# A change to a kernel

A Trainium2 kernel in Tile. Each change is traced through the code before it is run; then its result is given, and at the end why.

## The inputs

From the reference program:

~~~python
D_MODEL = 2048
BATCH = 1
SEQ = 256
DEPTH = 1
GRID_W = 64
MIX_W = D_MODEL
RWKV_W = MIX_W // 2
ATTN_W = MIX_W - RWKV_W
HEAD_DIM = 64
RWKV_HEADS = RWKV_W // HEAD_DIM
ATTN_Q_HEADS = ATTN_W // HEAD_DIM
ATTN_KV_HEADS = 4
KV_GROUPS = ATTN_Q_HEADS // ATTN_KV_HEADS
KV_W = ATTN_KV_HEADS * HEAD_DIM
DECAY_LORA = 96
AAA_LORA = 96
GATE_LORA = 256
GN_EPS = 64e-5
ROPE_THETA = 10000.0
ROPE_AXIS_DIM = HEAD_DIM // 2
Q_BLOCK = 128
NORM_EPS = 1e-6
PEER_HEADS = 8
PEER_KEY_DIM = 256
PEER_HALF = PEER_KEY_DIM // 2
N_KEYS = 128
N_EXPERTS = N_KEYS * N_KEYS
PEER_TOPK = 16
PEER_CHUNK = 128
RWKV_SPLITS = (RWKV_W, 2 * RWKV_W, 3 * RWKV_W,
               3 * RWKV_W + DECAY_LORA, 3 * RWKV_W + 2 * DECAY_LORA,
               3 * RWKV_W + 2 * DECAY_LORA + AAA_LORA, 3 * RWKV_W + 2 * DECAY_LORA + 2 * AAA_LORA)
RWKV_COLS = 3 * RWKV_W + 2 * DECAY_LORA + 2 * AAA_LORA + GATE_LORA
IN_SPLITS = (RWKV_COLS, RWKV_COLS + ATTN_W, RWKV_COLS + ATTN_W + KV_W)
def setup_inputs(seed: int = 0) -> dict:
    key = jax.random.key(seed)
    ks = jax.random.split(key, 32)
    L, D, C = DEPTH, D_MODEL, RWKV_W
    nrm = lambda k, shape, scale: jax.random.normal(k, shape, jnp.float32) * scale
    return {
        "x": nrm(ks[0], (BATCH, SEQ, D), 1.0),
        "w_in": nrm(ks[1], (L, D, IN_COLS), D ** -0.5),
        "mu_prev": jax.random.uniform(ks[2], (L, RWKV_COLS), jnp.float32, 0.0, 0.5),
        "mu_next": jax.random.uniform(ks[3], (L, RWKV_COLS), jnp.float32, 0.0, 0.5),
        "w0": jax.random.uniform(ks[4], (L, 2, C), jnp.float32, -6.0, -1.0),
        "w2": nrm(ks[5], (L, 2, DECAY_LORA, C), 0.5 * DECAY_LORA ** -0.5),
        "a0": nrm(ks[6], (L, 2, C), 0.1),
        "a2": nrm(ks[7], (L, 2, AAA_LORA, C), AAA_LORA ** -0.5),
        "g2": nrm(ks[8], (L, GATE_LORA, C), GATE_LORA ** -0.5),
        "k_k": 0.85 + nrm(ks[9], (L, C), 0.05),
        "k_a": 1.0 + nrm(ks[10], (L, C), 0.05),
        "r_k": nrm(ks[11], (L, RWKV_HEADS, HEAD_DIM), 0.1),
        "lnx_w": 1.0 + nrm(ks[12], (L, C), 0.02),
        "lnx_b": nrm(ks[13], (L, C), 0.01),
        "q_norm_w": 1.0 + nrm(ks[14], (L, HEAD_DIM), 0.02),
        "k_norm_w": 1.0 + nrm(ks[15], (L, HEAD_DIM), 0.02),
        "w_out": nrm(ks[16], (L, MIX_W, D), MIX_W ** -0.5),
        "norm1_w": 1.0 + nrm(ks[17], (L, D), 0.02),
        "norm2_w": 1.0 + nrm(ks[18], (L, D), 0.02),
        "w_pq": nrm(ks[19], (L, D, PEER_HEADS * PEER_KEY_DIM), D ** -0.5),
        "sub_keys": nrm(ks[20], (L, PEER_HEADS, 2, N_KEYS, PEER_HALF), PEER_HALF ** -0.5),
        "u_tab": nrm(ks[21], (L, N_EXPERTS, D), D ** -0.5),
        "v_tab": nrm(ks[22], (L, N_EXPERTS, D), 0.1),
        "normf_w": 1.0 + nrm(ks[23], (D,), 0.02),
    }
def setup_inputs(seed=0):
    import zlib
    import numpy as np
    out = dict(_drawn_inputs(seed))
    spreads = {}
    factors = {'w2': 5.91,
     'a0': 3.881,
     'k_k': 13.094,
     'k_a': 2.672,
     'lnx_w': 32.976,
     'lnx_b': 59.427,
     'q_norm_w': 8.0,
     'k_norm_w': 8.0,
     'norm1_w': 3.825,
     'norm2_w': 34.085,
     'normf_w': 8.29}
    for name, (base, spread) in spreads.items():
        noise = np.random.default_rng([zlib.crc32(name.encode()), seed]).standard_normal(out[name].shape)
        drawn = base * np.exp(spread * noise) if base else spread * noise
        out[name] = __import__('jax').numpy.asarray(drawn.astype(out[name].dtype))
    for name, factor in factors.items():
        out[name] = (out[name] * factor).astype(out[name].dtype)
    return out
~~~

## The kernel

This version passes the check below. Parts that the changes do not touch are left out, as marked.

~~~python
import numpy as np
import concourse.bass as bass
import concourse.tile as tile
from concourse import mybir
F = mybir.dt.float32
R = mybir.dt.float32r
BF = mybir.dt.bfloat16
U32 = mybir.dt.uint32
I32 = mybir.dt.int32
AF = mybir.ActivationFunctionType
OP = mybir.AluOpType
AX = mybir.AxisListType
PSUM = bass.MemoryType.PSUM
DRAM = bass.MemoryType.DRAM
PRM = {}
_o = 0
for _n, _w in (("mp", 30), ("mn", 30), ("w0", 16), ("a0", 16), ("kk", 8), ("ka", 8), ("rk", 8),
# ... lines 18 to 21 left out
CST = {}
_o = 0
for _n, _w in (("ident", 128), ("ones", 128), ("bones", 128), ("ml", 64), ("mr", 64),
               ("md", 32), ("h01", 2), ("carry", 256), ("iota", 128)):
    CST[_n] = (_o, _w)
    _o += _w
NCST = _o
RAWB = 4
# ... lines 30 to 35 stand in the diff
    def put(n, v):
        o, w = CST[n]
        c[:, o:o + w] = v.reshape(128, w)
    p = np.arange(128)
    h, l = p // 64, p % 64
    j = np.arange(64)
    put("ident", np.eye(128))
    put("ones", np.ones((128, 128)))
    put("bones", (h[:, None] == h[None]).astype(float))
    put("ml", (l[:, None] < j[None]).astype(float))
    put("mr", (l[:, None] <= j[None]).astype(float))
    put("md", -(l[:, None] % 32 < np.arange(32)[None]).astype(float))
    put("h01", np.stack([l < 32, l >= 32], 1).astype(float))
    put("carry", np.tile((np.arange(256) % 64 != 0).astype(float), (128, 1)))
    rot = np.zeros((128, 128))
    for q in range(128):
        b = q % 32
        if b < 16:
            rot[q + 16, q] = -1.0
        else:
            rot[q - 16, q] = 1.0
    swp = np.zeros((128, 128))
    swp[p, (p + 64) % 128] = 1.0
# ... lines 59 to 65 left out
    return c, np.concatenate([rot, swp, np.cos(ang), np.sin(ang)], 1).astype(np.float32)
def layout(i):
# ... lines 68 to 70 left out
    o["xT"] = np.ascontiguousarray(x.T.reshape(16, 128, 256).transpose(1, 0, 2))
# ... lines 72 to 102 left out
    l2 = np.concatenate([f("w2")[0], f("a2")[0]], 0).reshape(4, 96, 4, 256)
# ... lines 104 to 112 left out
def body(tc, a, out, dbg={}):
    nc = tc.nc
    V, S, G, T = nc.vector, nc.scalar, nc.gpsimd, nc.tensor
    open_pools = []
    def pool(name, bufs=1, space=None, side=None):
        kw = {k: v for k, v in (("space", space), ("side", side)) if v is not None}
        if space is None or space == PSUM:
            kw["reuse_waits"] = "tile"
        c = tc.tile_pool(name=name, bufs=bufs, **kw)
        p = c.__enter__()
        open_pools.append((p, c))
        return p
# ... lines 125 to 131 left out
    def mm(o, l, r, start=True, stop=True):
        T.matmul(o, l, r, start=start, stop=stop, skip_group_check=True)
    def act(o, i, f=AF.Copy, **kw):
        S.activation(o, i, f, **kw)
    def tt(e, o, x, y, op):
        e.tensor_tensor(o, x, y, op=op)
# ... lines 138 to 141 left out
    C = lambda n: cst[:, CST[n][0]:CST[n][0] + CST[n][1]]
    Pm = lambda n, j=0, w=1: prm[:, PRM[n][0] + j:PRM[n][0] + j + w]
    ident, ones, bones = C("ident"), C("ones"), C("bones")
# ... lines 145 to 148 left out
    hw0 = der[:, 30:46]
    V.tensor_scalar(hw0, Pm("w0", 0, 16), 0.5, None, op0=OP.mult)
    ha0 = der[:, 46:62]
    V.tensor_scalar(ha0, Pm("a0", 0, 16), 0.5, None, op0=OP.mult)
    ka1 = der[:, 62:70]
    V.tensor_scalar(ka1, Pm("ka", 0, 8), -1.0, 1.0, op0=OP.mult, op1=OP.add)
# ... lines 155 to 157 left out
    rstdb = const.tile([128, 256], F)
# ... lines 159 to 167 left out
    def rsqrt(pool_, o, x, n, scale, add, guard=None):
        w = pool_.tile([128, 4, n], F, name=f"rs{n}")
        v, y, q, h = (w[:, j] for j in range(4))
        V.tensor_scalar(v, x, scale, add, op0=OP.mult, op1=OP.add)
        V.tensor_scalar(h.bitcast(I32), v.bitcast(I32), 1, None, op0=OP.logical_shift_right)
# ... lines 173 to 186 left out
    def bank(tag="pr"):
        return ps.tile([128, 512], F, name=tag, bufs=NB[tag])
    def pj(w=256):
        return pp.tile([128, w], F, name="pj")
    two = lambda p: p.rearrange("p (a b) -> p a b", a=2)
    stp = pool("st2")
    todo, raws, hl = [], {}, {}
    at_ = {"load": 0, "split": 0, "use": 0}
    def load_piece():
        i = at_["load"]
        raws[i] = stp.tile([128, 8, 128], F, name="raw", bufs=RAWB)
        todo[i][0](raws[i])
        at_["load"] += 1
    def split_piece():
        i = at_["split"]
        raw = raws.pop(i)
        H = stp.tile([128, 8, 128], R, name="wH", bufs=AHEAD + 1)
        L = stp.tile([128, 8, 128], R, name="wL", bufs=AHEAD + 1)
        act(H, raw)
        tt(todo[i][2], L, raw, H.bitcast(F), OP.subtract)
        hl[i] = (H, L)
        at_["split"] += 1
    def go():
        i = at_["use"]
        while at_["load"] < min(len(todo), i + AHEAD + RAWB):
            if at_["load"] >= at_["split"] + RAWB:
                split_piece()
            load_piece()
        while at_["split"] < min(len(todo), i + AHEAD + 1):
            split_piece()
        todo[i][1](*hl.pop(i))
        at_["use"] += 1
    def from_rows(src):
        return lambda raw: nc.sync.dma_start(raw, src)
    tasks = []
    def step():
        for t in list(tasks):
            if next(t, StopIteration) is StopIteration:
                tasks.remove(t)
    xp, done, zs, sgl_, tl_ = {}, set(), {}, [], []
# ... lines 227 to 240 stand in the diff
        V.scalar_tensor_tensor(zs[:, 1:], z[:, :-1], Pm("mp", n), zs[:, 1:], op0=OP.mult, op1=OP.add)
        V.scalar_tensor_tensor(zs[:, :-1], z[:, 1:], Pm("mn", n), zs[:, :-1], op0=OP.mult, op1=OP.add)
    def ev_lora(n, p):
        if n == 24:
            tl_.append(wk.tile([128, 4, 256], F, name="tl"))
        t = tl_[0][:, n - 24] if n < 28 else sgl[:, n - 28]
        yield from shift(n, p, t)
# ... lines 248 to 253 stand in the diff
    def ev_unit(n, p):
        nm, u, i = "rkv"[n // 8], n % 8 // 2, n % 2
        if i == 0:
            zs[nm, u] = wk.tile([128, 2, 256], F, name="z" + nm, bufs=2)
# ... lines 258 to 271 stand in the diff
                for b in range(2):
                    s = slice(b * 128, (b + 1) * 128)
# ... lines 274 to 280 stand in the diff
    def out_attn(n):
        def use(H, L):
            p = pj()
            for k in range(8):
                mm3(p, H[:, k], L[:, k], yS[0][:, 8 + k, 0], yS[0][:, 8 + k, 1], k == 0, k == 7)
            tasks.append(add_out([(n, p)]))
        return from_rows(a["wout"][n, :, 8:16, :]), use, V
# ... lines 288 to 296 left out
    def out_scan(m):
        def use(H, L):
            o = []
            for i in range(2):
                p = pj()
                for k in range(4):
                    mm3(p, H[:, 4 * i + k], L[:, 4 * i + k], yS[0][:, k, 0], yS[0][:, k, 1], k == 0, k == 3)
                o.append((2 * m + i, p))
            tasks.append(add_out(o))
        return two_rows(m, 0), use, V
    sqs = {}
    def square_sum(n):
        for b in range(2):
            mm(pss[:, b:b + 1], sqs[n][:, b * 128:(b + 1) * 128], ones[:, 0:1], n + b == 3, n == 15)
    def late(m):
        def use(H, L):
            for i in range(2):
                n = 2 * m + i
                p = bank()[:, :256] if n % 2 else pj()
# ... lines 316 to 337 left out
    def query(n, c):
        def use(H, L):
# ... lines 340 to 363 left out
        w = skp.tile([128, 128], F, name="mr", bufs=2)
# ... lines 365 to 367 left out
    def up(i, j, c, eng):
        def use(H, L):
            if c == 0:
                upp[i, j] = bank() if j else pj(512)
# ... lines 372 to 378 left out
        return from_rows(a["u"][2 * i + j, :, c:c + 8, :]), use, eng
    pd = {}
    def down(g, dc, e0, eng):
        last = g == 15 and dc == 3
        def part(b, e0, H, L):
            aH, aL = aHL[g]
            t = slice(b * 128, (b + 1) * 128)
            for e in range(2):
                mm3(pd[0][b], aH[:, e0 + e, t], aL[:, e0 + e, t], H[:, e], L[:, e], e0 + e == 0, e0 + e == 7)
        def use(H, L):
            H, L = (t.rearrange("p (e a) b -> p e (a b)", e=2) for t in (H, L))
            if e0 == 0:
                pd[0] = [bank("pc") for _ in range(2)]
            if last and e0 == 4:
                pd[1] = H, L
                return
            for b in range(2):
                if last and e0 == 6:
                    part(b, 4, *pd[1])
                part(b, e0, H, L)
                if e0 == 6:
                    o = acc[:, b, dc * 512:(dc + 1) * 512]
                    tt(V, o, pd[0][b], o, OP.add)
# ... lines 402 to 414 stand in the diff
    todo += [out_scan(m) for m in range(8)]
    NO = len(todo)
    todo += [late(m) for m in range(8)]
    todo += [query(n, c) for n in range(16) for c in (0, 8)]
    ups = [(i, j, c) for i in range(64) for j in range(2) for c in (0, 8)]
    eng_of = lambda: V if len(todo) % 3 == 0 else G
    for r, (i, j, c) in enumerate(ups[:4 * NSB]):
        todo.append(up(i, j, c, V if 9 <= r < ROUTE + 68 else G))
    for g in range(16):
        for dc in range(4):
            for e0 in range(0, 8, 2):
                todo.append(down(g, dc, e0, eng_of()))
        for x in ups[4 * NSB + 16 * g:4 * NSB + 16 * g + 16]:
            todo.append(up(*x, eng_of()))
# ... lines 429 to 434 left out
    pro = pool("pro", side="right")
    xrs = [pro.tile([128, 4, 256], F, name=f"xr{c}") for c in range(4)]
    def tokens(c):
        for k in range(4):
            n = 4 * c + k
            act(xS[:, n, 0], xrs[c][:, k], AF.Copy, scale=Pm("n1", n))
            V.scalar_tensor_tensor(xS[:, n, 1], xrs[c][:, k], Pm("n1", n), xS[:, n, 0].bitcast(F),
                                   op0=OP.mult, op1=OP.subtract)
    def squares(c):
        sq = pro.tile([128, 4, 256], F, name="xq", bufs=2)
        act(sq, xrs[c], AF.Square)
# ... lines 446 to 460 stand in the diff
    rstd = const.tile([128, 2, 1], F)
# ... lines 462 to 470 stand in the diff
            mm(pss[:, b:b + 1], sms[c][:, b * 128:(b + 1) * 128], ones[:, 0:1], c + b == 0, c == 3)
    rsqrt(const, rstd[:, :, 0], pss, 2, 1.0 / 2048, 1e-6)
    go()
    psb = bank("pt")[:, :256]
    for b in range(2):
        T.transpose(psb[:, b * 128:(b + 1) * 128], rstd.to_broadcast([128, 2, 128])[:, b], ident)
    act(rstdb, psb)
    step()
# ... lines 479 to 486 stand in the diff
        p = bank(bt)[:, :8].rearrange("p (b i h) -> p b i h", b=2, i=2)
        for b in range(2):
            for i in range(2):
                mm(p[:, b, i], sq[:, i, b * 128:(b + 1) * 128], bones[:, 0:128:64], b + i == 0, True)
        rsqrt(pl, s1, p.rearrange("p b i h -> p (b i h)"), 8, scale, add, guard)
    def headspread(s2, s1, bt="pr"):
        p = two(bank(bt))
        for i in range(2):
            for b in range(2):
                T.transpose(p[:, i, b * 128:(b + 1) * 128],
                            s2[:, 4 * b + 2 * i:4 * b + 2 * i + 2].rearrange("p h n -> p (h n)"), ident)
        return p
    def widen(pl, s1, name, bufs=1):
        s2 = pl.tile([128, 8, 64], F, name=name, bufs=bufs)
        act(s2, s1[:, :, None].to_broadcast([128, 8, 64]))
        return s2
    D2 = [dr.tile([4, 128, 4, 8, 64], F, name=f"D{u}") for u in range(4)]
    DV = [dr.tile([4, 128, 4, 64], F, name=f"V{u}") for u in range(4)]
    own = [slice(0, 64), slice(64, 128)]
    oth = own[::-1]
    Ptp = [wk.tile([128, 4, 65], F, name=f"Pt{i}") for i in range(2)]
    for i in range(2):
        V.memset(Ptp[i][:, :, 0:1], 1.0)
    def rev(t, d):
        return t[:, ::-1] if d else t
    c4 = lambda t: t.rearrange("p (c n) -> p c n", n=64)
    bc4 = lambda n, s: C(n)[s, None, :].to_broadcast([C(n)[s].shape[0], 4, C(n).shape[1]])
    ALL = slice(0, 128)
    tri, pcs, kks, ksums, los = {}, {}, {}, {}, {}
    def heads_of(u):
        if u % 2 == 0:
            k = u // 2
            tri[k] = (ldp.tile([128, 32, 32], F, name="L21", bufs=2), ldp.tile([128, 32, 32], F, name="Ld"))
# ... lines 520 to 526 stand in the diff
        yield
# ... lines 528 to 537 stand in the diff
            while not ((9 + 2 * u,) in done and (u < 2 or ("P", u - 2) in done)):
# ... lines 539 to 633 stand in the diff
                V.scalar_tensor_tensor(ksum[:, i], ksum[:, i], rkh[:, 2 * u + i:2 * u + i + 1], zr[:, i],
                                       op0=OP.mult, op1=OP.mult)
            yield
            p = bank()
            mm(p, bones, ksum)
            tt(V, yb[:, 2 * u:2 * u + 2], two(p), zv, OP.mult)
            done.add(("P", u))
    f32 = lambda t: t.rearrange("p a b -> p (a b)")
    inv = {}
    def inverse(k):
        Ld = tri[k][1]
        tt(V, Ld, Ld, C("md")[:, :, None].to_broadcast([128, 32, 32]), OP.mult)
        yield
        Ts = hole(0, [128, 32, 32])
        V.transpose(f32(Ts), f32(Ld))
        yield
        tm = hole(2, [128, 1024])
        for r in range(1, 31):
            o = tm[:, :(31 - r) * r].rearrange("p (t c) -> p t c", c=r)
            tt(V, o, Ts[:, r + 1:, r:r + 1].to_broadcast([128, 31 - r, r]),
               Ts[:, r:r + 1, :r].to_broadcast([128, 31 - r, r]), OP.mult)
# ... lines 655 to 663 left out
    def merge(k):
        L21 = tri[k][0]
        T1, T2 = inv[k]
        for j, u in enumerate((2 * k, 2 * k + 1)):
            TT = hole(2, [128, 16, 64])
            g = slice(16 * j, 16 * j + 16)
            for x in range(2):
                act(TT[:, :, 32 * x:32 * x + 32], T2[:, :, g].rearrange("p t g -> p g t"), AF.Copy,
                    scale=C("h01")[:, x:x + 1])
            p = bank().rearrange("p (g n) -> p g n", n=32)
            for i in range(16):
                for h in range(2):
                    mm(p[64 * h + 32:64 * h + 64, i], L21[64 * h:64 * h + 32, 16 * j + i],
                       T1[64 * h:64 * h + 32, :, 16 * j + i])
            G1 = hole(4, [128, 16, 32])
            for h in range(2):
                s = slice(64 * h + 32, 64 * h + 64)
                act(G1[s], p[s])
            yield
            p = bank().rearrange("p (g n) -> p g n", n=32)
            for i in range(16):
                for h in range(2):
                    s = slice(64 * h + 32, 64 * h + 64)
                    mm(p[64 * h:64 * h + 32, i], G1[s, i], T2[s, :, 16 * j + i])
            for h in range(2):
                s = slice(64 * h, 64 * h + 32)
                act(TT[s, :, 32:64], p[s])
            for ch in range(4):
                nc.sync.dma_start(D2[u][:, :, ch, 7].rearrange("c p n -> p c n"), TT[:, 4 * ch:4 * ch + 4])
            yield
# ... lines 694 to 745 stand in the diff
                yield
            yield from qk_block(g, Pm("qn"))
            done.add(("qk", g))
    pes, pts, sms_, pys = {}, {}, {}, {}
    def scores(e):
        at2 = pools["at2"]
# ... lines 752 to 763 stand in the diff
        pes[e] = at2.tile([128, 2, 256], F, name="pe", bufs=2)
        for b in range(2):
            act(pes[e][:, b], p[:, b], AF.Exp, scale=0.125, bias=mx[:, b:b + 1],
                accum_out=sms_[g][:, b, hq:hq + 1])
    def turned(e):
        p = two(bank())
        pe = pes.pop(e)
        for sb in range(2):
            for b in range(2):
                T.transpose(p[:, sb, b * 128:(b + 1) * 128], pe[:, b, sb * 128:(sb + 1) * 128], ident)
        pts[e] = pools["at2"].tile([128, 2, 256], F, name="pt", bufs=2)
        act(pts[e], p)
    def values(e):
        g, hq = divmod(e, 4)
        if hq == 0:
            pys[g] = bank("pt").rearrange("p (b a n) -> p b a n", a=4, n=64)
# ... lines 780 to 794 stand in the diff
            if e > 1:
                values(e - 2)
            if 0 < e < 17:
                turned(e - 1)
            if e < 16:
                while ("qk", g) not in done:
                    yield
                scores(e)
            yield
    def attended():
        for g in range(4):
            while not (g in yA and yS):
                yield
            y = yA[g].rearrange("p b a n -> p b (a n)")
            p = two(bank())
            for j in range(2):
                for b in range(2):
                    T.transpose(p[:, j, b * 128:(b + 1) * 128], y[:, b, j * 128:(j + 1) * 128], ident)
            s = slice(8 + 2 * g, 10 + 2 * g)
            act(yS[0][:, s, 0], p)
            tt(V, yS[0][:, s, 1], p, yS[0][:, s, 0].bitcast(F), OP.subtract)
            yield
        done.add("A")
    QD = nc.scalar
    heads8 = [(j, ch, h) for j in range(2) for ch in range(4) for h in range(2)]
    p8 = lambda: bank("pc").rearrange("p (j c n) -> p j c n", j=2, c=4)
    def chunk_load(us, c):
        PK = [pools["ck"].tile([128, 4, 8, 64], F, name="PK", bufs=4) for _ in us]
        VV = pools["ck"].tile([128, 2, 4, 2, 64], F, name="VV", bufs=2)
        for j, u in enumerate(us):
            QD.dma_start(PK[j], D2[u][c])
            for h in range(2):
                QD.dma_start(VV[oth[h], j, :, h], DV[u][(c + h) % 4, oth[h]])
        return PK, VV
    def chain(k):
        us, Pc = (2 * k, 2 * k + 1), pcs[k]
        rwc = pools["rwc"]
        heads = heads8
        y = ldp.tile([128, 32, 32], F, name="L21", bufs=2)
        y = y.rearrange("p (j i a) b -> p j i (a b)", j=2, i=2).rearrange("p j i (c n) -> p j i c n", n=64)
        N = None
        nxt = chunk_load(us, 0)
        yield
        for c in range(4):
# ... lines 839 to 848 stand in the diff
                mm(pX[own[h], j, ch], PK[j][r, ch, h], VV[r, j, ch, h])
            X = rwc.tile([128, 2, 4, 64], F, name="X")
            act(X, pX)
            yield
            pY = p8()
            if c:
                for j, ch, h in heads:
                    mm(pY[own[h], j, ch], N[own[h], j, ch], PK[j][own[h], ch, 6], j + ch == 0, False)
            pU = p8()
            for j, ch, h in heads:
                mm(pU[own[h], j, ch], PK[j][own[h], ch, 7], X[own[h], j, ch])
            act(VV[own[0], :, :, 0], pU[own[0]], AF.Copy, scale=-1.0)
            V.tensor_scalar(VV[own[1], :, :, 1], pU[own[1]], -1.0, None, op0=OP.mult)
            yield
            if c < 3:
                pN = p8()
                for j, ch, h in heads:
                    mm(pN[own[h], j, ch], PK[j][:, ch, 4 + h], VV[:, j, ch, h])
                N2 = rwc.tile([128, 2, 4, 64], F, name="N", bufs=2)
                pcb = Pc[:, :, :, c:c + 1].to_broadcast([128, 2, 4, 64])
                if c:
# ... lines 870 to 875 stand in the diff
            if c < 2:
                act(yf, pY[:, :, 0:2])
                act(yw, pY[:, :, 2:4])
            else:
                tt(V, yf, pY[:, :, 0:2], yf, OP.add)
                tt(V, yw, pY[:, :, 2:4], yw, OP.add)
# ... lines 882 to 888 stand in the diff
        done.add(("C", k))
    def epilogue(u, y):
        rwc = pools["rwc"]
        j_ = u % 2
        g2 = rwc.tile([128, 2, 256], F, name=f"g2{j_}")
        nc.sync.dma_start(g2, a["g2"][u])
        p = bank("pc")
        mm(p, bones, y)
        V.scalar_tensor_tensor(y, two(p), -1.0 / 64, y, op0=OP.mult, op1=OP.add)
        q = rwc.tile([128, 2, 256], F, name="N", bufs=2)
        act(q, y, AF.Square)
        yield
        s1 = rwc.tile([128, 8], F, name=f"s1{j_}")
        headsum(rwc, q, s1, 1.0 / 64, 64e-5, bt="pc")
        s2 = widen(rwc, s1, "N", 2)
        yield
        tt(V, y, y, headspread(s2, s1, bt="pc"), OP.mult)
        for i in range(2):
            j = 2 * u + i
            act(y[:, i], y[:, i], AF.Identity, scale=Pm("lw", j), bias=Pm("lb", j))
        p = bank("pc")
        for i in range(2):
            for k in range(2):
                mm(p[:, i * 256:(i + 1) * 256], g2[:, k, i * 128:(i + 1) * 128], sgl[:, k], k == 0, k == 1)
# ... lines 913 to 918 stand in the diff
        act(yS[0][:, s, 0], y)
        tt(V, yS[0][:, s, 1], y, yS[0][:, s, 0].bitcast(F), OP.subtract)
    def chains():
        for k in range(2):
            while not (("M", k) in done and "ck" in pools):
                yield
            yield from chain(k)
    x2T = []
    x2 = lambda n: x2T[n // 4][:, n % 4]
    yS = []
    def reorder():
# ... lines 930 to 936 stand in the diff
            yield
# ... lines 938 to 944 stand in the diff
        if i == NX and not yS:
            yS.append(actp.tile([128, 16, 2, 256], R, name="xy"))
        if NX <= i < NA:
            ok = "A" in done and bool(x2T)
# ... lines 949 to 956 stand in the diff
    close(pools["ck"], pools["rwc"], pools["at2"], at, ldp, yB)
    close(yp)
    accp = pool("accp", side="right")
    hhp = pool("hhp", side="right")
    hh = hhp.tile([128, 16, 2, 256], R, name="hh")
    tk = pool("tk", side="right")
    skp = pool("skp", side="right")
    s2p = pool("s2p", side="right")
    pss = bank("pc")
# ... lines 966 to 968 left out
    for m in range(8):
        go()
# ... lines 971 to 974 left out
    rb2 = const.tile([128, 256], F, name="rstdb")
# ... lines 976 to 978 left out
    def sums(h, b):
        v, w = val[:, b, 2 * h], val[:, b, 2 * h + 1]
        cd = cds[h, b] = tk.tile([128, 80], F, name="cd", bufs=3)
        act(cd[:, 0:16], w, AF.Identity, bias=v[:, 0:1])
        for i in range(1, 8):
            act(cd[:, 8 + 8 * i:16 + 8 * i], w[:, 0:8], AF.Identity, bias=v[:, i:i + 1])
        act(cd[:, 72:80], v[:, 8:16], AF.Identity, bias=w[:, 0:1])
    def second():
        for h, b in list(cds):
            w = tk.tile([128, 80], F, name="mr2", bufs=2)
# ... lines 989 to 1018 left out
    SX.append(actp.tile([128, 16, 2, 256], F, name="xy"))
    def turn(b, c):
# ... lines 1021 to 1030 left out
        V.tensor_reduce(gs, gt, axis=AX.X, op=OP.add)
# ... lines 1032 to 1035 left out
        row, col = (tk.tile([128, 128], U32, name=n) for n in ("row", "col"))
        V.tensor_scalar(row, bx, 3, None, op0=OP.logical_shift_right)
        V.tensor_scalar(col, bx, 7, None, op0=OP.bitwise_and)
        mx, i0, g8 = (tk.tile([128, 128], F, name=n) for n in ("mx", "i0", "g8"))
        act(mx, bx, AF.Relu, bias=shift[:, 0:1])
        act(i0, row, AF.Relu, bias=shift[:, 1:2])
        act(g8, row, AF.Abs, bias=shift[:, 1:2])
        act(g8, g8, AF.Relu, bias=shift[:, 2:3], scale=-8.0)
# ... lines 1044 to 1104 left out
    for _ in parts:
# ... lines 1106 to 1160 left out
        act(fo, fo, AF.Copy, scale=rf)
# ... lines 1162 to 1217 left out
    for g in range(16):
        nxt = ready(g + 1) if g < 15 else iter(())
# ... lines 1220 to 1227 left out
        for _ in nxt:
# ... lines 1229 to 1231 left out
        if g == 10:
            for c in range(4):
                nfb.append(sp[0].tile([128, 512], F, name="S"))
# ... lines 1235 to 1250 left out
~~~

## The check

Each version is built for the chip and then run in the instruction-level simulator with its race detector on. The run must end, and the outputs must be finite and agree with the reference within bounds. A version can fail by a data race, a semaphore race, a deadlock, NaN or inf, wrong values, a read of memory that it has not written, or a refusal by the build. The simulator fills memory that was never written with NaN and refuses most reads of bytes that still belong to an earlier tile. Tile gives a tile its slot at its first write; tiles of one tag take their slots in the order in which the code first writes them, while other ready work may be reordered; a deadlock over slots is found when the kernel is built. The race detector takes semaphore waits and drains, with what follows from them, as order. Queue order serves between TensorE's matmuls and transposes, except in the row-tile case below; on another engine it does not order a compute instruction's write after an earlier compute instruction's read, whatever the distance. It also counts as data races, when nothing orders them, two engines on one PSUM bank and 32-partition quadrant, reads included; two matmuls from different row tiles of one tiling mode into one bank and quadrant; and two Pool instructions in which different Q7 cores both read or both write the same 16 partitions, the cores being counted from each operand's start partition. A wait on an engine's compute instruction covers its earlier compute instructions. Most reads of SBUF or PSUM bytes last written under another tensor's name are refused, padding included.

## Change 1, to the kernel above

~~~diff
--- before.py
+++ after.py
@@ -30,6 +30,7 @@
 NSB = 26
 AHEAD = 3
 ROUTE = 21
+IRATE = (3, 4)
 EXPC = float(np.exp(-0.5))
 def constants():
     c = np.zeros((128, NCST), np.float32)
@@ -227,14 +228,14 @@
     def x_block(n, c, evict):
         def use(H, L):
             if c == 0:
-                xp[n] = pj()
+                xp[n] = bank()[:, :256] if n == 24 else pj()
             for k in range(8):
                 mm3(xp[n], H[:, k], L[:, k], xS[:, c + k, 0], xS[:, c + k, 1], c + k == 0, c + k == 15)
             if c:
                 tasks.append(evict(n, xp.pop(n)))
         return from_rows(a["win"][n, :, c:c + 8, :]), use, V
     def shift(n, p, zs):
-        z = wk.tile([128, 256], F, name="z", bufs=2)
+        z = pools.get("at2", wk).tile([128, 256], F, name="z", bufs=2)
         tt(V, z, p, rstdb, OP.mult)
         act(zs, z, AF.Identity, scale=c0[:, n:n + 1])
         yield
@@ -248,6 +249,8 @@
         yield
         if n < 26:
             act(t, t, AF.Tanh)
+        if n == 27:
+            done.add("tl")
         elif n > 27:
             act(t, t, AF.Tanh, scale=0.5)
             G.tensor_scalar(t, t, 0.5, 0.5, op0=OP.mult, op1=OP.add)
@@ -258,14 +261,18 @@
         yield from shift(n, p, zs[nm, u][:, i])
         done.add((n,))
     def ev_attn(n, p):
-        tt(V, zA[:, (n - 30) // 2, n % 2], p, rstdb, OP.mult)
+        g = (n - 30) // 2
+        if g not in zA:
+            zA[g] = (at if g in (0, 4) else pools["at2"]).tile([128, 2, 256], F, name=f"zA{g}")
+        tt(V, zA[g][:, n % 2], p, rstdb, OP.mult)
         done.add((n,))
         yield
-    pv2 = []
+    pv2, vA, zA, pools = [], [], {}, {}
     def v_piece(c):
         def use(H, L):
             if c == 0:
                 pv2.extend(pj() for _ in range(2))
+                vA.append(at.tile([128, 2, 256], F, name="vA"))
             H, L = (t.rearrange("p (a b) n -> p a (b n)", b=2) for t in (H, L))
             for k in range(4):
                 kk_ = 4 * c + k
@@ -274,7 +281,7 @@
                     mm3(pv2[b], xS[:, kk_, 0, s], xS[:, kk_, 1, s], H[:, k], L[:, k], kk_ == 0, kk_ == 15)
             if c == 3:
                 for b in range(2):
-                    act(vA[:, b], pv2[b], AF.Identity, scale=rstd[:, b])
+                    act(vA[0][:, b], pv2[b], AF.Identity, scale=rstd[:, b])
                 done.add("V")
         return (lambda raw: nc.sync.dma_start(raw.rearrange("p (a b) n -> p a (b n)", b=2),
                                               a["wv"][:, 4 * c:4 * c + 4, :])), use, V
@@ -402,13 +409,15 @@
                     if g == 15:
                         finish(b, dc, o)
         return from_rows(a["v"][g, dc, :, e0:e0 + 2].rearrange("p e (a b) -> p (e a) b", a=4)), use, eng
-    blocks = [(n, ev_lora) for n in range(24, 30)]
+    blocks = [(8, ev_unit), (9, ev_unit)] + [(n, ev_lora) for n in range(24, 28)]
     for u in range(4):
-        blocks += [(b + 2 * u + i, ev_unit) for b in (8, 0, 16) for i in range(2)]
+        blocks += [(b + 2 * u + i, ev_unit) for b in (8, 0, 16)[u == 0:] for i in range(2)]
     blocks += [(n, ev_attn) for n in (38, 39, 30, 31)]
     todo += [x_block(n, c, ev) for n, ev in blocks for c in (0, 8)]
     todo += [v_piece(c) for c in range(4)]
+    NQ = len(todo)
     todo += [x_block(n, c, ev_attn) for n in range(32, 38) for c in (0, 8)]
+    todo += [x_block(n, c, ev_lora) for n in (28, 29) for c in (0, 8)]
     NX = len(todo)
     todo += [out_attn(n) for n in range(16)]
     NA = len(todo)
@@ -446,15 +455,16 @@
         sm = pro.tile([128, 256], F, name="xs", bufs=4)
         V.tensor_reduce(sm, sq.rearrange("p k t -> p t k"), axis=AX.X, op=OP.add)
         return sm
-    for c in range(4):
+    nc.sync.dma_start(xrs[0], a["xT"][:, 0:4, :])
+    load_piece()
+    for c in range(1, 4):
         nc.sync.dma_start(xrs[c], a["xT"][:, 4 * c:4 * c + 4, :])
-        if c == 1:
+        if c > 1:
             load_piece()
-    load_piece()
     nc.sync.dma_start(cst, a["cst"])
     tokens(0)
+    split_piece()
     tokens(1)
-    split_piece()
     tokens(2)
     split_piece()
     tokens(3)
@@ -462,9 +472,11 @@
     dr = pool("dr", 1, DRAM)
     wk = pool("wk", 1)
     go()
+    go()
     sms = [squares(0), squares(1)]
     go()
     sms += [squares(2), squares(3)]
+    go()
     pss = bank("pt")[:, 0:2]
     for c in range(4):
         for b in range(2):
@@ -479,8 +491,6 @@
     close(pro)
     ldp = pool("ldp", 1, side="right")
     at = pool("at", side="right")
-    zA = at.tile([128, 5, 2, 256], F, name="zA")
-    vA = at.tile([128, 2, 256], F, name="vA")
     go()
     step()
     def headsum(pl, sq, s1, scale, add, guard=None, bt="pr"):
@@ -520,7 +530,7 @@
             pcs[k] = ldp.tile([128, 2, 4, 4], F, name="Pc", bufs=2)
         zk = zs["k", u]
         kk = kks[u] = wk.tile([128, 2, 256], F, name="kk", bufs=2)
-        kq = wk.tile([128, 2, 256], F, name="kq")
+        kq = ksums[u] = wk.tile([128, 2, 256], F, name="ks", bufs=2)
         for i in range(2):
             act(kk[:, i], zk[:, i], AF.Copy, scale=Pm("kk", 2 * u + i))
         act(kq, kk, AF.Square)
@@ -528,10 +538,10 @@
         s1 = wk.tile([128, 8], F, name="s1")
         headsum(wk, kq, s1, 1.0, 0.0, 1e12)
         yield
-        s2 = widen(wk, s1, "kq")
+        s2 = kq.rearrange("p i t -> p (i t)").rearrange("p (g n) -> p g n", n=64)
+        act(s2, s1[:, :, None].to_broadcast([128, 8, 64]))
         yield
         tt(V, kk, kk, headspread(s2, s1), OP.mult)
-        ksums[u] = wk.tile([128, 2, 256], F, name="ks", bufs=2)
         done.add(("head", u))
     def all_heads():
         for u in range(4):
@@ -539,95 +549,115 @@
                 yield
             yield from heads_of(u)
             yield
-    def operands(u, i):
-        zk, zr, zv = (zs[n, u] for n in "krv")
-        kk, ksum, Pc = kks[u], ksums[u], pcs[u // 2][:, u % 2]
+    def operands(u, i, d):
+        zk, kk, ksum, Pc = zs["k", u], kks[u], ksums[u], pcs[u // 2][:, u % 2]
         L21, Ld = tri[u // 2]
         tl = tl_[0]
         tile_ = lambda shape, n: wk.tile(shape, F, name=f"{n}{i}")
-        for d in range(2):
-            ch = 2 * d + i
-            j = 2 * u + i
-            lo = los[u, d]
-            p = bank()
-            mm(p[:, :256], lo[:, 0, i * 128:(i + 1) * 128], tl[:96, d])
-            mm(p[:, 256:], lo[:, 1, i * 128:(i + 1) * 128], tl[:96, 2 + d])
-            sg, av, a2 = (tile_([128, 256], n) for n in ("sg", "av", "a2"))
-            act(sg, p[:, :256], AF.Tanh, scale=0.5, bias=hw0[:, d * 8 + j:d * 8 + j + 1])
-            act(av, p[:, 256:], AF.Tanh, scale=0.5, bias=ha0[:, d * 8 + j:d * 8 + j + 1])
-            G.tensor_scalar(sg, sg, 0.5, 0.5, op0=OP.mult, op1=OP.add)
-            G.tensor_scalar(av, av, 0.5, 0.5, op0=OP.mult, op1=OP.add)
-            G.tensor_scalar(a2, av, Pm("ka", j), ka1[:, j:j + 1], op0=OP.mult, op1=OP.add)
-            vp = tile_([128, 5, 64], "vp")
-            G.tensor_copy(vp[:, 1:5], c4(rev(zv[:, i], d)))
-            G.tensor_copy(vp[:, 0], c4(rev(zv[:, i], d))[:, 3])
-            yield
-            cs = tile_([128, 256], "cs")
-            V.tensor_tensor_scan(cs, C("carry"), rev(sg, d), 0.0, op0=OP.mult, op1=OP.add)
-            Pt = Ptp[i]
-            iP = tile_([128, 256], "iP")
-            act(Pt[:, :, 1:], c4(cs), AF.Exp, scale=-EXPC)
-            act(iP, cs, AF.Exp, scale=EXPC)
-            act(Pc[:, ch], Pt[:, :, 64])
-            tt(V, av, kk[:, i], av, OP.mult)
-            kd = ksum[:, i] if d == 0 else a2
-            tt(V, kd, zk[:, i], a2, OP.mult)
-            yield
-            AK = tile_([128, 4, 2, 64], "AK")
-            pk = tile_([128, 4, 7, 64], "pk")
+        ch = 2 * d + i
+        j = 2 * u + i
+        lo = los[u, d]
+        p = bank()
+        mm(p[:, :256], lo[:, 0, i * 128:(i + 1) * 128], tl[:96, d])
+        mm(p[:, 256:], lo[:, 1, i * 128:(i + 1) * 128], tl[:96, 2 + d])
+        sg, av, a2 = (tile_([128, 256], n) for n in ("sg", "av", "a2"))
+        act(sg, p[:, :256], AF.Tanh, scale=0.5, bias=hw0[:, d * 8 + j:d * 8 + j + 1])
+        act(av, p[:, 256:], AF.Tanh, scale=0.5, bias=ha0[:, d * 8 + j:d * 8 + j + 1])
+        G.tensor_scalar(sg, sg, 0.5, 0.5, op0=OP.mult, op1=OP.add)
+        G.tensor_scalar(av, av, 0.5, 0.5, op0=OP.mult, op1=OP.add)
+        G.tensor_scalar(a2, av, Pm("ka", j), ka1[:, j:j + 1], op0=OP.mult, op1=OP.add)
+        yield
+        yield
+        cs = tile_([128, 256], "cs")
+        V.tensor_tensor_scan(cs, C("carry"), rev(sg, d), 0.0, op0=OP.mult, op1=OP.add)
+        Pt = Ptp[i]
+        iP = tile_([128, 256], "iP")
+        act(Pt[:, :, 1:], c4(cs), AF.Exp, scale=-EXPC)
+        act(iP, cs, AF.Exp, scale=EXPC)
+        act(Pc[:, ch], Pt[:, :, 64])
+        tt(V, av, kk[:, i], av, OP.mult)
+        kd = ksum[:, i] if d == 0 else a2
+        tt(V, kd, zk[:, i], a2, OP.mult)
+        yield
+        yield
+        while not {(1 + 2 * u,), (17 + 2 * u,)} <= done:
+            yield
+        zr, zv = zs["r", u], zs["v", u]
+        AK = tile_([128, 4, 3, 64], "AK")
+        pk = tile_([128, 4, 7, 64], "pk")
+        tt(V, AK[:, :, 0], c4(rev(av, d)), c4(iP), OP.mult)
+        tt(V, AK[:, :, 1], c4(rev(kd, d)), c4(iP), OP.mult)
+        act(AK[own[1], :, 2], AK[own[1], :, 0])
+        tt(V, pk[:, :, 0], c4(rev(kk[:, i], d)), Pt[:, :, 0:64], OP.mult)
+        tt(V, pk[:, :, 6], c4(rev(zr[:, i], d)), Pt[:, :, 1:], OP.mult)
+        if d:
+            tt(V, ksum[:, i], ksum[:, i], kd, OP.add)
+        vp = tile_([128, 5, 64], "vp")
+        G.tensor_copy(vp[:, 1:5], c4(rev(zv[:, i], d)))
+        G.tensor_copy(vp[:, 0], c4(rev(zv[:, i], d))[:, 3])
+        half.add((u, i, d))
+        yield
+        yield
+        while turn:
+            yield
+        turn.add(1)
+        vf = vp.rearrange("p c n -> p (c n)")
+        p = bank()
+        for w in range(4):
+            T.transpose(p[:, w * 128:(w + 1) * 128], vf[:, w * 64:w * 64 + 128], ident)
+        Ah = [[AK[s, c, h:h + 2].rearrange("p a n -> p (a n)") for h, s in enumerate(own)] for c in range(4)]
+        ph = [bank("pc").rearrange("p (c n) -> p c n", c=4) for _ in own]
+        for c in range(4):
             for h, s in enumerate(own):
-                tt(V, AK[s, :, h], c4(rev(av, d))[s], c4(iP)[s], OP.mult)
-                tt(V, AK[s, :, 1 - h], c4(rev(kd, d))[s], c4(iP)[s], OP.mult)
-                tt(V, pk[s, :, h], c4(rev(kk[:, i], d))[s], Pt[s, :, 0:64], OP.mult)
-            tt(V, pk[:, :, 6], c4(rev(zr[:, i], d)), Pt[:, :, 1:], OP.mult)
-            if d:
-                tt(V, ksum[:, i], ksum[:, i], kd, OP.add)
-            yield
-            vf = vp.rearrange("p c n -> p (c n)")
-            p = bank()
-            for w in range(4):
-                T.transpose(p[:, w * 128:(w + 1) * 128], vf[:, w * 64:w * 64 + 128], ident)
-            ph = [bank("pc").rearrange("p (c n) -> p c n", c=4) for _ in own]
-            for c in range(4):
-                for h, s in enumerate(own):
-                    mm(ph[h][:, c], AK[s, c].rearrange("p a n -> p (a n)"), pk[s, c, h:7:6 - h])
-            pa = bank("pt")
-            for c in range(4):
-                T.transpose(pa[:, c * 128:(c + 1) * 128], AK[:, c].rearrange("p a n -> p (a n)"), ident)
-            p = p.rearrange("p (w h n) -> p w h n", w=4, h=2)
-            Vm = tile_([128, 4, 64], "Vm")
-            for h in range(2):
-                act(Vm[oth[h]], p[oth[h], :, h])
-            nc.sync.dma_start(DV[u][:, :, ch].rearrange("w p n -> p w n"), Vm)
-            yield
-            g = 16 * (u % 2) + 4 * ch
+                mm(ph[h][:, c], Ah[c][h], pk[s, c, 0:7:6])
+        pa = bank("pt").rearrange("p (c h n) -> p c h n", c=4, h=2)
+        for c in range(4):
             for h, s in enumerate(own):
-                p = ph[h]
-                tt(V, pk[oth[h], :, h], p[oth[h], :, 0:64], bc4("ml", oth[h]), OP.mult)
-                tt(V, pk[:, :, 2 + h], p[:, :, 64:128], bc4("mr", ALL), OP.mult)
-                act(L21[64 * h:64 * h + 32, g:g + 4], p[64 * h:64 * h + 32, :, 32:64], AF.Copy, scale=-1.0)
-                for b in range(2):
-                    q = slice(64 * h + 32 * b, 64 * h + 32 * b + 32)
-                    act(Ld[q, :, g:g + 4], p[q, :, 32 * b:32 * b + 32].rearrange("p g t -> p t g"))
-            act(pk[:, :, 4:6], pa.rearrange("p (c h n) -> p c h n", c=4, h=2))
-            nc.sync.dma_start(D2[u][:, :, ch, 0:7].rearrange("c p x n -> p c x n"), pk)
-            yield
+                T.transpose(pa[:, c, h], Ah[c][h], ident[s, s])
+        p = p.rearrange("p (w h n) -> p w h n", w=4, h=2)
+        Vm = tile_([128, 4, 64], "Vm")
+        for h in range(2):
+            act(Vm[oth[h]], p[oth[h], :, h])
+        nc.sync.dma_start(DV[u][:, :, ch].rearrange("w p n -> p w n"), Vm)
+        yield
+        yield
+        g = 16 * (u % 2) + 4 * ch
+        for h, s in enumerate(own):
+            p = ph[h]
+            tt(V, pk[oth[h], :, 1], p[oth[h], :, 0:64], bc4("ml", oth[h]), OP.mult)
+            tt(V, pk[:, :, 2 + h], p[:, :, 64:128], bc4("mr", ALL), OP.mult)
+            act(L21[64 * h:64 * h + 32, g:g + 4], p[64 * h:64 * h + 32, :, 32:64], AF.Copy, scale=-1.0)
+            for b in range(2):
+                q = slice(64 * h + 32 * b, 64 * h + 32 * b + 32)
+                act(Ld[q, :, g:g + 4], p[q, :, 32 * b:32 * b + 32].rearrange("p g t -> p t g"))
+        act(pk[:, :, 4:6], pa)
+        turn.clear()
+        D = D2[u][:, :, ch].rearrange("c p x n -> p c x n")
+        nc.sync.dma_start(D[own[0], :, 0:7], pk[own[0]])
+        for x, y in ((slice(0, 1), slice(1, 2)), (slice(1, 2), slice(0, 1)), (slice(2, 7), slice(2, 7))):
+            nc.sync.dma_start(D[own[1], :, x], pk[own[1], :, y])
+        fin[u] = fin.get(u, 0) + 1
+    half, turn = set(), set()
     fin = {}
-    def lane(i):
+    def operand_tasks():
+        last = {}
         for u in range(4):
-            while not (("head", u) in done and (17 + 2 * u,) in done and (1 + 2 * u,) in done):
+            while not (("head", u) in done and "tl" in done):
                 yield
-            if i == 0:
-                for d in range(2):
-                    los[u, d] = wk.tile([96, 2, 256], F, name=f"lo{d}")
-                    nc.sync.dma_start(los[u, d], a["l2"][u][:, d::2])
-            for _ in range(1 + 2 * i):
-                yield
-            yield from operands(u, i)
-            fin[u] = fin.get(u, 0) + 1
+            for d in range(2):
+                los[u, d] = wk.tile([96, 2, 256], F, name=f"lo{d}")
+                nc.sync.dma_start(los[u, d], a["l2"][u][:, d::2])
+            for d in range(2):
+                for i in range(2):
+                    while i in last and last[i] not in half:
+                        yield
+                    last[i] = (u, i, d)
+                    tasks.append(operands(u, i, d))
+                    for _ in range(3):
+                        yield
     def bonuses():
         for u in range(4):
-            while fin.get(u, 0) < 2:
+            while fin.get(u, 0) < 4:
                 yield
             ksum, zr, zv = ksums[u], zs["r", u], zs["v", u]
             for i in range(2):
@@ -694,52 +724,47 @@
         done.add(("M", k))
     def inverses():
         for k in range(2):
-            while ("P", 2 * k + 1) not in done:
+            while fin.get(2 * k + 1, 0) < 4:
                 yield
-            rate = (3, 4)[k]
+            rate = IRATE[k]
             for n, _ in enumerate(inverse(k)):
                 if n % rate == rate - 1:
                     yield
             yield
             yield from merge(k)
-    def late_pools():
-        pools["at2"] = pool("at2", side="right")
-        rope = pools["at2"].tile([128, 768], F, name="rope")
-        nc.sync.dma_start(rope, a["rope"])
-        for n, (s, e) in {"rot": (0, 128), "swp": (128, 256), "cos": (256, 512), "sin": (512, 768)}.items():
-            RP[n] = rope[:, s:e]
-        kW.append(pools["at2"].tile([128, 2, 256], F, name="kW"))
-    pools, RP, kW = {}, {}, []
+    rope = at.tile([128, 768], F, name="rope")
+    nc.sync.dma_start(rope, a["rope"])
+    RP = {"rot": rope[:, 0:128], "swp": rope[:, 128:256], "cos": rope[:, 256:512], "sin": rope[:, 512:768]}
+    kW = at.tile([128, 2, 256], F, name="kW")
     c2 = lambda n: RP[n][:, None, :].to_broadcast([128, 2, 256])
     def qk_block(n, w):
-        at2 = pools["at2"]
-        z = zA[:, n]
-        q = at2.tile([128, 2, 256], F, name="aq")
+        z = zA[n]
+        q = at.tile([128, 2, 256], F, name="aq")
         act(q, z, AF.Square)
         act(z, z, AF.Copy, scale=w)
         yield
-        s1 = at2.tile([128, 8], F, name="s1")
-        headsum(at2, q, s1, 1.0 / 64, 1e-6)
-        yield
-        s2 = widen(at2, s1, "aq")
+        s1 = at.tile([128, 8], F, name="s1")
+        headsum(at, q, s1, 1.0 / 64, 1e-6)
+        yield
+        s2 = widen(at, s1, "aq")
         yield
         tt(V, z, z, headspread(s2, s1), OP.mult)
         yield
         p = bank()
         mm(p, RP["rot"], z)
-        q = at2.tile([128, 2, 256], F, name="aq")
+        q = at.tile([128, 2, 256], F, name="aq")
         tt(V, q, two(p), c2("sin"), OP.mult)
         tt(V, z, z, c2("cos"), OP.mult)
         yield
         tt(V, z, z, q, OP.add)
         yield
     def all_qk():
-        while not ({(38,), (39,)} <= done and "at2" in pools):
+        while not {(38,), (39,)} <= done:
             yield
         yield from qk_block(4, Pm("kn"))
         p = bank()
-        mm(p, RP["swp"], zA[:, 4])
-        act(kW[0], two(p))
+        mm(p, RP["swp"], zA[4])
+        act(kW, two(p))
         yield
         for g in range(4):
             while not {(30 + 2 * g,), (31 + 2 * g,)} <= done:
@@ -752,12 +777,12 @@
         g, hq = divmod(e, 4)
         i, h = divmod(hq, 2)
         s = slice(64 * h, 64 * h + 64)
-        kt = zA[s, 4, g // 2] if g % 2 == h else kW[0][s, g // 2]
+        kt = (zA[4] if g % 2 == h else kW)[s, g // 2]
         if hq == 0:
             sms_[g] = at2.tile([128, 2, 4], F, name="sm", bufs=2)
         p = two(bank())
         for b in range(2):
-            mm(p[:, b], zA[s, g, i, b * 128:(b + 1) * 128], kt)
+            mm(p[:, b], zA[g][s, i, b * 128:(b + 1) * 128], kt)
         mx = at2.tile([128, 2], F, name="mx", bufs=2)
         V.tensor_reduce(mx, p, axis=AX.X, op=OP.max)
         V.tensor_scalar(mx, mx, -0.125, None, op0=OP.mult)
@@ -780,15 +805,15 @@
         py, pt = pys[g], pts.pop(e)
         for b in range(2):
             for sb in range(2):
-                mm(py[:, b, hq], pt[:, sb, b * 128:(b + 1) * 128], vA[:, sb, g * 64:(g + 1) * 64],
+                mm(py[:, b, hq], pt[:, sb, b * 128:(b + 1) * 128], vA[0][:, sb, g * 64:(g + 1) * 64],
                    sb == 0, sb == 1)
         if hq == 3:
-            yA[g] = pools["at2"].tile([128, 2, 4, 64], F, name="yA")
+            yA[g] = zA[g].rearrange("p b (a n) -> p b a n", n=64)
             V.reciprocal(sms_[g], sms_[g])
             tt(V, yA[g], py, sms_[g][:, :, :, None].to_broadcast([128, 2, 4, 64]), OP.mult)
     yA = {}
     def attend():
-        while not (NX <= at_["use"] + 2 and ("P", 3) in done and "V" in done and ("qk", 0) in done):
+        while not ("at2" in pools and "V" in done and ("qk", 0) in done):
             yield
         for e in range(18):
             g, hq = divmod(e, 4)
@@ -839,10 +864,6 @@
             PK, VV = nxt
             if c < 3:
                 nxt = chunk_load(us, c + 1)
-            if c:
-                act(VV[own[0], :, :, 0], N[own[0]])
-                V.tensor_copy(VV[own[1], :, :, 1], N[own[1]])
-                yield
             pX = p8()
             for j, ch, h in heads:
                 r = ALL if c else oth[h]
@@ -870,6 +891,8 @@
                     tt(V, N2, pN, N, OP.add)
                 tt(V, N2, N2 if c else pN, pcb, OP.mult)
                 N = N2
+                for h in range(2):
+                    V.tensor_copy(nxt[1][own[h], :, :, h], N[own[h]])
             for j, ch, h in heads:
                 mm(pY[own[h], j, ch], VV[:, j, ch, h], PK[j][:, ch, 2 + h], not c, True)
             yf, yw = y[:, :, :, c], y[:, :, :, 3 - c, ::-1]
@@ -882,7 +905,7 @@
             yield
         es = [epilogue(u, y[:, j].rearrange("p a c n -> p a (c n)")) for j, u in enumerate(us)]
         for _ in es[0]:
-            next(es[1])
+            next(es[1], None)
             yield
         for _ in es[1]:
             pass
@@ -913,6 +936,8 @@
         gt = rwc.tile([128, 2, 256], F, name=f"g2{j_}")
         act(gt, two(p))
         yield
+        while not yS:
+            yield
         tt(V, y, y, yb[:, 2 * u:2 * u + 2], OP.add)
         tt(V, y, y, gt, OP.mult)
         s = slice(2 * u, 2 * u + 2)
@@ -930,7 +955,7 @@
         while ("P", 3) not in done:
             yield
         close(wk)
-        late_pools()
+        pools["at2"] = pool("at2", side="right")
         pools["rwc"] = pool("rwc", 1)
         pools["ck"] = pool("ck")
         while ("M", 1) not in done:
@@ -938,7 +963,8 @@
         for k in range(4):
             x2T.append(hole(k, [128, 4, 256]))
             nc.sync.dma_start(x2T[k], a["xT"][:, 4 * k:4 * k + 4])
-    tasks += [all_heads(), lane(0), lane(1), bonuses(), inverses(), reorder(), all_qk(), attend(), attended(), chains()]
+    tasks += [all_heads(), operand_tasks(), bonuses(), inverses(), reorder(), all_qk(), attend(), attended(), chains()]
+    slots = 0
     while at_["use"] < NO or ("C", 1) not in done:
         i = at_["use"]
         ok = i < NO
@@ -949,8 +975,13 @@
         elif NA <= i < NO:
             ok = ("C", 0) in done
         for u in range(2, 4):
-            if 12 + 12 * u < i < NX and ("P", u - 2) not in done:
+            if 8 + 12 * u < i < NX and ("P", u - 2) not in done:
                 ok = False
+        if NQ < i < NX and "at2" not in pools:
+            ok = False
+        slots += 1
+        if "at2" in pools and i < NX and slots % 2:
+            ok = False
         if ok:
             go()
         step()
~~~

### Trace

1. The hunks, in diff order.
 - Constant `IRATE`.
 - `x_block`: block 24 accumulates in `bank()` instead of `pj()`.
 - `shift`: `z` comes from `at2` once that pool exists.
 - `ev_lora`: adds `done.add("tl")` at n == 27.
 - `ev_attn` and `v_piece`: `zA` becomes five tiles and `vA` becomes a list.
 - `blocks` and `todo`: new order, new `NQ`, LoRA blocks 28 and 29 moved to the end.
 - Prologue: loads and splits reordered, extra `go()` calls.
 - `heads_of`: `kq`, `ks` and `s2` share one tile.
 - `operands`: one (u, i, d) per task, `AK` with three slots, `pk` slot 0 shared by both heads, 64-row transposes into `pa`, split DMAs to `D2`.
 - `operand_tasks` replaces `lane`, and `fin` counts to 4.
 - `inverses` waits on `fin`.
 - Rope, `kW` and `aq` move to `at`, and `yA` aliases `zA`.
 - `chain`: the copies of `N` into `VV` move one chunk earlier.
 - `epilogue` waits for `yS`, and the main loop has new gates.

2. `ev_lora`. `if n < 26: act(t, t, AF.Tanh)`, then `if n == 27: done.add("tl")`, `elif n > 27`. For n = 24 and 25 the tanh still runs. For 26 none is due. For 27 the flag is set. For 28 and 29 the 0.5 path runs as before. The tasks for 24 to 26 are appended earlier, each with the same number of yields, so "tl" comes after the whole of `tl_[0]` is traced. This closes.

3. Could block order starve a gate? Six leading blocks and four more for u = 0 make 10 blocks, or 20 pieces; u = 1 adds 12, making 32. So u = 2 starts at index 32, and `8 + 12 * u` is 32 for u = 2 and 44 for u = 3. Index 32 itself may run; it is the c = 0 piece, which evicts nothing. Index 33 waits for ("P", 0), which needs `fin[0] == 4`, and that needs blocks 0, 1, 8, 9, 16, 17 and 24 to 27, all below 32. No cycle shows here.

4. Does anything use `wk` after `close(wk)`? The gate `NQ < i < NX and "at2" not in pools` lets only piece NQ (block 32, c = 0) run before `at2` exists. Evictions of 32 to 37 take `pools["at2"]`, and 28 and 29 take `z` from `at2` through `pools.get`. Blocks 30, 31, 38 and 39 use `at`. The names have writers before readers.

5. `heads_of`: `act(kq, kk, AF.Square)`, read by `headsum`; then `s2` is a view of the same tile, written and read by `headspread`; later `ksum[:, i]` is written at d = 0 in `operands`. It is one tile with one name, and the dependencies follow the accesses. The later write comes after ("head", u). Closed.

6. `operands`, data layout. Previously `AK[s, :, h]` held the a-part and `AK[s, :, 1 - h]` the k-part: head 0 is [a, k] and head 1 is [k, a]. Now slot 0 is a, slot 1 is k, and slot 2 on `own[1]` is a copy of a. `AK[s, c, h:h + 2]` gives [a, k] for h = 0 and [k, a] for h = 1. `AK[own[0], :, 2]` is never written, but nothing reads it. `pk[s, c, 0:7:6]` takes slots 0 and 6. Values agree.

7. The DMAs to `D`. `D[own[0], :, 0:7]` is direct. For `own[1]`, D slot 0 takes pk slot 1 (masked `ph[0]`) and D slot 1 takes pk slot 0. Before, `pk[own[1], :, 0]` held masked `ph[0]` and `pk[own[1], :, 1]` held kk times P. The contents in DRAM match.

8. Matmuls into `ph`. `Ah[c][h]` sits on partitions 0-63 for h = 0 and 64-127 for h = 1, so K is 64 and the row tiles differ. The outputs are `ph[0]` and `ph[1]`, two separate `bank("pc")` tiles. Different row tiles go to different banks, so this pair is safe.

9. Transposes into `pa`. The line was one 128-row transpose per chunk, `T.transpose(pa[:, c * 128:(c + 1) * 128], AK[:, c]...., ident)`, K = 128. Now: `pa = bank("pt")`, and for each c and each h, `T.transpose(pa[:, c, h], Ah[c][h], ident[s, s])`. The input is [64, 128], the identity is the matching [64, 64] block on the same partitions, and the output is [128, 64] fp32, that is 256 bytes per partition at columns 128c + 64h. Shapes and values are legal: head 0 gives rows [a; k] and head 1 gives [k; a].
 The placement: c = 0, h = 0 reads partitions 0-63, row tile 0; c = 0, h = 1 reads partitions 64-127, row tile 64. Both write all four quadrants of the one 2 KiB bank of `pa`. The middle trip (c = 1, h = 1 followed by c = 2, h = 0) alternates the same way, and the last pair (c = 3) as well. Eight transposes alternate row tiles 0 and 64 in one bank.

10. Does anything order these pairs? They are consecutive on TensorE, with no read of `pa` between them and no other-engine dependency that separates them: `AK` and `ident` are ready for all eight. No wait is written between them, and the dependency between two TensorE writes is queue order only. The Trainium skill's PSUM page states that different row tiles may not access one PSUM bank at the same time, that hardware does not restrict it, and that two writes from different row tiles of one mode into one bank and quadrant raise the collision error. Disjoint columns do not help, since the collision is by bank and quadrant. The check counts exactly this pair, and its exception removes queue order across row tiles.

11. Could the transposes avoid row tiling? The Trainium skill's TensorE page says the row position follows from where the operands start in SBUF, and that a transpose is a matmul with a mode set. A 64-row operand starting at 64 cannot be at row position 0. Other places compare: `chain` writes `pU[own[h], ...]` from rows `own[h]`, which are disjoint quadrants; `merge` writes partitions 64h+32 from rows 64h, also disjoint. Only `pa` mixes row tiles of one mode within a quadrant.

12. Remaining places. `operand_tasks`: `los[u, d]` is read before the first yield of `operands`, and three yields follow each append, so the next u's load is traced after the reads. `turn` is set for two steps and cleared unconditionally, so lanes do not block for ever. In `chain`, `nxt[1][own[h], :, :, h]` receives `N[own[h]]`, while the DMA fills `oth[h]`: disjoint partitions of one tile, complete before chunk c + 1 reads ALL. `next(es[1], None)` closes a stop. `while not yS` in `epilogue` waits on `i == NX`, which the ("C", 0) gate, applied only from NA, does not block. `yA[g]` overwrites `zA[g]` after the scores of group g are traced. None gives an earlier certain fault; the space total cannot be formed, since pool lines are left out.

13. Weighing: the `pa` transposes are met in the first operand task, on every schedule, with adjacent instructions and no wait between. Values would agree, so the race detector is what objects. A build refusal over slots or space would come earlier, but no printed line shows one. The forecast is a PSUM data race between transposes of row tiles 0 and 64 into `pa`.

Verdict before the run: it fails with a data race (chance of passing: 8 in 100).

### Result

The version failed with a data race.

~~~text
PsumBankConflict: PSUM bank conflict (core 0): PE WRITE(pt_1141) and the earlier PE WRITE(pt_1141) both use PSUM bank 2, partitions 0-31, and nothing orders them: the earlier instruction is PE instruction #611 and engine PE is only synchronized with PE instructions through #526. PSUM collision: two Tensor Engine matmuls from different row tiles (stationary operands at SBUF partitions 0 and 64, tiling mode 64x128) write the same PSUM bank quadrant (partitions 0-127 and 0-127) without ordering. The PE array runs different row tiles of one tiling mode concurrently; on trn2 this is NRT error 1004 (PSUM_COLLISION) at 4 or more fp32 columns per matmul and silently wrong sums at 1-2 columns.
Prior Instruction I-1142 :  PE Matmult out=[dt.float32@pt_1141_set:[[512, 128], [1, 64]]] in=[dt.float32@cst_58_set:[[930, 64], [1, 64]], dt.float32@AK0_1039_set:[[768, 64], [1, 128]]] start_tensor_calc=True stop_tensor_calc=True is_transpose=True tile_size=(64, 128) tile_position=(0, 0) 
Current Instruction I-1143 :  PE Matmult out=[dt.float32@pt_1141_set+64:[[512, 128], [1, 64]]] in=[dt.float32@cst_58_set+59584:[[930, 64], [1, 64]], dt.float32@AK0_1039_set+49216:[[768, 64], [1, 128]]] start_tensor_calc=True stop_tensor_calc=True is_transpose=True tile_size=(64, 128) tile_position=(64, 0) 
~~~

## Trying a fix

Steps 9 and 10 found this. Instructions I-1142 and I-1143 are the transposes at c = 0 for h = 0 and h = 1: AK0 at partitions 0 and 64, columns 0 and 64 of pt_1141. A repair must use all 128 rows for both heads.

~~~diff
--- before.py
+++ after.py
@@ -588,5 +588,5 @@
         tt(V, AK[:, :, 0], c4(rev(av, d)), c4(iP), OP.mult)
         tt(V, AK[:, :, 1], c4(rev(kd, d)), c4(iP), OP.mult)
-        act(AK[own[1], :, 2], AK[own[1], :, 0])
+        act(AK[:, :, 2], AK[:, :, 0])
         tt(V, pk[:, :, 0], c4(rev(kk[:, i], d)), Pt[:, :, 0:64], OP.mult)
         tt(V, pk[:, :, 6], c4(rev(zr[:, i], d)), Pt[:, :, 1:], OP.mult)
@@ -614,5 +614,5 @@
         for c in range(4):
             for h, s in enumerate(own):
-                T.transpose(pa[:, c, h], Ah[c][h], ident[s, s])
+                mm(pa[:, c, h], AK[:, c, h:h + 2].rearrange("p a n -> p (a n)"), ident[:, s])
         p = p.rearrange("p (w h n) -> p w h n", w=4, h=2)
         Vm = tile_([128, 4, 64], "Vm")
~~~

Each product now has K = 128, so no row tiles alternate in `pa`; `ident[:, s]` selects one head's 64 columns and keeps [a; k] and [k; a]. The full copy fills slot 2 on the other head's rows, which zeros multiply, so no NaN enters. No tile, slot or byte is added. The risks are fp32 matmul rounding in place of a transpose and a second fault later in the run, which stopped early. Chance of passing: 80 in 100.

The patched version read memory that it had not written, or went out of bounds.

~~~text
RuntimeError: Attempt to read data for sbuf tensor sgl_78 (id: 10) accessed memory that's uninitialized
~~~

### A second try, on top of the first

The race of the first try is no longer reported; another fault that it hid now shows. The message names `sgl_78`. The gate tile `sgl` is written by `ev_lora` for n = 28 and 29, which the change moved to the end of the x blocks. `epilogue` reads `sgl[:, k]` in its gate matmuls, but its only new wait, `while not yS`, stands after that read, so a chain that ends early traces the read first. Moving that wait up is not enough: `yS` is filled at `i == NX`, one step after block 29's task starts, and this task still has two steps to go, standing behind `chains()` in `tasks`. A repair has to supply a flag set after the last write of each half. `epilogue` then waits for both before it takes its bank. The flag `(n,)` follows the other blocks' form.

~~~diff
--- before.py
+++ after.py
@@ -255,4 +255,5 @@
             act(t, t, AF.Tanh, scale=0.5)
             G.tensor_scalar(t, t, 0.5, 0.5, op0=OP.mult, op1=OP.add)
+            done.add((n,))
     def ev_unit(n, p):
         nm, u, i = "rkv"[n // 8], n % 8 // 2, n % 2
@@ -930,4 +931,6 @@
             j = 2 * u + i
             act(y[:, i], y[:, i], AF.Identity, scale=Pm("lw", j), bias=Pm("lb", j))
+        while not {(28,), (29,)} <= done:
+            yield
         p = bank("pc")
         for i in range(2):
~~~

Both halves of `sgl` are now traced before any gate matmul. No gate below `NX` waits for a chain, so blocks 28 and 29 still run and the wait ends. The wait holds no untaken bank; when `es[0]` ends, the flags are set, so draining `es[1]` does not spin. No tile is added. What remains is a further hidden fault, or a slot order altered by the later gate matmuls. Chance of passing: 80 in 100.

The patched version passed the check.

The run confirms both patches together; neither the added flags nor the wait ran alone, and no chip ran the patched version. It cures both faults. The first try's "A repair must use all 128 rows for both heads" is false: a bank per row tile, as for `ph`, satisfies the rule too. The second try's "A repair has to supply a flag set after the last write of each half" is false as well: block 28's task is appended before block 29's and has as many yields, so one flag set after block 29's last write covers both halves, and putting the two blocks back at the front needs no flag. The patch gives up the 64-row transposes: each head's product now also multiplies the other head's rows by zeros, and slot 2 is copied on all partitions.

## Why change 1 failed

The deciding rule is in the message and in the Trainium skill's PSUM page: two row tiles of one tiling mode may not write one bank and quadrant unordered, and disjoint columns do not help. The kernel before the change used all 128 rows per transpose, hence one row tile.

On a chip the fault would be real too: at 64 columns per transpose, above the message's threshold, it is a collision error and not only a wrong sum.

The second fault has another rule. Dependencies come from the accesses in the order in which they are traced, so a read traced before its writer does not wait for that writer, and here it meets memory never written. Before the change the LoRA blocks 28 and 29 stood in the first six blocks, ahead of every `ev_unit` block that a chain needs; no wait on `sgl` was required. Once they came last among the x blocks, the matmul needs a wait on something that is set after the final writes of both halves; `yS` is set before block 29's final write is traced.

The trace in hindsight. Step 4's "The names have writers before readers" does not hold for `sgl`: blocks 28 and 29 write it, and no line of the failing version makes the matmul in `epilogue` that reads it wait for them. Step 12 looked at `while not yS` there but did not ask who writes `sgl` before the matmul that stands earlier. The run of the first try, which ended at the uninitialized read, shows what the missing wait does; the patched version adds it, with a flag for each block.

Steps 9 and 10 decided the first result and hold. Step 11 rightly separates `chain` and `merge`, whose row tiles of one mode write disjoint quadrants. The result settles step 11's question, since the transposes are row-tiled, and step 13's doubt about a refusal over slots or space: the build ended.

To carry over. When a full-height transpose or matmul is split into pieces that start at different partitions, check that pieces from different row tiles of one tiling mode do not write the same PSUM bank and quadrant with only queue order between them; disjoint columns do not separate them. When a writer is moved later in the program, look up each reader of its tile and check that it is still traced after the last write that it needs.
